# A change to a kernel

A Trainium2 kernel in raw Bass. Each change is traced through the code before it is run; then its result is given, and at the end why.

## The inputs

From the reference program:

~~~python
D_MODEL = 1024
BATCH = 1
SEQ = 1024
DEPTH = 1
DEC_BATCH = 8
DEC_SEQ = 4
PAST_LEN = 1024
PAGE_SIZE = 128
POOL_WIDTH = D_MODEL // 2
POOL_WINDOWS = (2, 4, 8, 16)
POOL_GROUP = POOL_WIDTH // len(POOL_WINDOWS)
POOL_HIST = max(POOL_WINDOWS) - 1
ATTN_WIDTH = D_MODEL - POOL_WIDTH
HEAD_DIM = 64
N_HEADS = ATTN_WIDTH // HEAD_DIM
IDX_HEADS = 4
IDX_DIM = 64
TOPK_MAX = 256
Q_BLOCK = 128
D_FF = 4 * D_MODEL
NORM_EPS = 1e-6
NEG_INF = -1e30
IN_SPLITS = (POOL_WIDTH, ATTN_WIDTH, ATTN_WIDTH, ATTN_WIDTH,
             IDX_HEADS * IDX_DIM, IDX_DIM, IDX_HEADS)
IN_WIDTH = sum(IN_SPLITS)
kernel_name = 'hymba_pool_dsa_hybrid_step'
_drawn_inputs = setup_inputs
def setup_inputs(seed: int = 0) -> dict:
    key = jax.random.key(seed)
    ks = jax.random.split(key, 20)
    n_pages = PAST_LEN // PAGE_SIZE
    n_used = DEC_BATCH * n_pages
    n_pool = (n_used * 5) // 4
    f32 = jnp.float32
    nrm = lambda k, s, sc=1.0: jax.random.normal(k, s, f32) * sc
    page_table = jax.random.permutation(ks[7], n_pool)[:n_used].reshape(DEC_BATCH, n_pages).astype(jnp.int32)
    return {
        'x_prompt': nrm(ks[0], (BATCH, SEQ, D_MODEL)),
        'x_sample': nrm(ks[1], (DEC_BATCH, DEC_SEQ, D_MODEL)),
        'cache_k': nrm(ks[2], (DEPTH, n_pool, PAGE_SIZE, N_HEADS, HEAD_DIM)),
        'cache_v': nrm(ks[3], (DEPTH, n_pool, PAGE_SIZE, N_HEADS, HEAD_DIM)),
        'cache_kidx': nrm(ks[4], (DEPTH, n_pool, PAGE_SIZE, IDX_DIM)),
        'state_pool': nrm(ks[5], (DEPTH, DEC_BATCH, POOL_HIST, POOL_WIDTH)),
        'page_table': page_table,
        'ln1': 1.0 + nrm(ks[8], (DEPTH, D_MODEL), 0.1),
        'w_in': nrm(ks[9], (DEPTH, D_MODEL, IN_WIDTH), D_MODEL ** -0.5),
        'w_pool': nrm(ks[10], (DEPTH, len(POOL_WINDOWS), POOL_GROUP, POOL_GROUP), POOL_GROUP ** -0.5),
        'pool_scale': 1.0 + nrm(ks[11], (DEPTH, POOL_WIDTH), 0.1),
        'w_out': nrm(ks[12], (DEPTH, D_MODEL, D_MODEL), D_MODEL ** -0.5),
        'ln2': 1.0 + nrm(ks[13], (DEPTH, D_MODEL), 0.1),
        'w_ff1': nrm(ks[14], (DEPTH, D_MODEL, D_FF), D_MODEL ** -0.5),
        'w_ff2': nrm(ks[15], (DEPTH, D_FF, D_MODEL), D_FF ** -0.5),
        'ln_f': 1.0 + nrm(ks[16], (D_MODEL,), 0.1),
    }
def setup_inputs(seed=0):
    import zlib
    import numpy as np
    out = dict(_drawn_inputs(seed))
    spreads = {}
    factors = {}
    for name, (base, spread) in spreads.items():
        noise = np.random.default_rng([zlib.crc32(name.encode()), seed]).standard_normal(out[name].shape)
        drawn = base * np.exp(spread * noise) if base else spread * noise
        out[name] = __import__('jax').numpy.asarray(drawn.astype(out[name].dtype))
    for name, factor in factors.items():
        out[name] = (out[name] * factor).astype(out[name].dtype)
    return out
~~~

## The kernel

This version passes the check below. Parts that the changes do not touch are left out, as marked.

~~~python
import concourse.bass as bass
from concourse import mybir
from contextlib import ExitStack
def hymba_pool_dsa_step(nc, x_prompt, x_sample, cache_k, cache_v, cache_kidx, state_pool, page_table,
                        ln1, w_in, w_pool, pool_scale, w_out, ln2, w_ff1, w_ff2, ln_f,
                        y_prompt, y_sample, k_prompt, v_prompt, kidx_prompt, pool_prompt,
                        k_sample, v_sample, kidx_sample, pool_sample):
    F = mybir.dt.float32
    R = mybir.dt.float32r
    I = mybir.dt.int32
    BF = mybir.dt.bfloat16
    U8 = mybir.dt.uint8
    ALU = mybir.AluOpType
    ACT = mybir.ActivationFunctionType
    P = 128
    NP, D = x_prompt.shape[1], x_prompt.shape[2]
    NB, TS = x_sample.shape[0], x_sample.shape[1]
    NS = NB * TS
    T = NP + NS
    KC = D // P
    H, DH = cache_k.shape[3], cache_k.shape[4]
    PAGE = cache_k.shape[2]
    NPG = page_table.shape[1]
    NPOOL = cache_k.shape[1]
    DI = cache_kidx.shape[3]
    AW = H * DH
    PW = state_pool.shape[3]
    HIST = state_pool.shape[2]
    IH = (w_in.shape[2] - PW - 3 * AW - DI) // (DI + 1)
    DFF = w_ff1.shape[2]
    EPS = 1e-6
    NEG = -1e30
    TOPK = min(256, NP // 4)
    NT = NP // P + 1
    QB = NP // P
    TG = [(0, 384), (384, 384), (768, T - 768)]
    TB = [(0, 4), (4, 8), (8, 9)]
    rows = [P] * (NT - 1) + [NS]
    SK = NPG * PAGE + NS
    G = 2
    BG = NB // G
    PS = 4
    HQ = H * TS
    first_ranked = TOPK // P
    ranked = list(range(first_ranked, QB))
    NR = len(ranked) + 1
    NA = 3
    search = ranked[:NR - 1 - NA] + [ranked[-1]] + ranked[NR - 1 - NA:-1] + [QB]
    ND = NR - NA
# ... lines 50 to 53 left out
    C4 = AW // P
    N_QI, N_KI, N_U, N_V, N_K, N_Q = 0, 2, 3, 3 + C4, 3 + 2 * C4, 3 + 3 * C4
    N_OUT = 3 + 4 * C4
    N_FF = N_OUT + KC
    FG = 4
    NG = DFF // (FG * P)
# ... lines 60 to 78 left out
    h_spill = nc.dram_tensor("h_spill", [NT, P, D], F, kind="Internal").ap()
    ctx = ExitStack()
    with ctx:
        base = (nc.sbuf_base + 31) // 32 * 32
        def at(name, off, shape, dt):
            return nc.alloc_sbuf_tensor_at(name, shape, dt, offset=base + off, align_bytes=16)
        A_X = 0
        A_Q = A_X + 2 * KC * T * 4
        A_K = A_Q + C4 * T * 4
        A_V = A_K + C4 * T * 4
        A_M = A_V + NT * AW * 4
        A_T = A_M + (moff[QB] + T) * 4
        A_W = A_T + KC * T * 4
        A_S = A_W + 6 * KC * P * 4
        XN = KC * T * 4
        def reg(name, off, n, dt=F):
            return at(name, off, [P, n], dt)
# ... lines 96 to 106 left out
        qT = at("qT", A_Q, [P, C4, T], F)
# ... lines 108 to 114 left out
        A_KT = A_V + (SK + 2 * IH * NB * (NS + TS)) * 4
# ... lines 116 to 121 left out
        SO = moff[QB]
# ... lines 123 to 127 left out
        RT = P * first_ranked
# ... lines 129 to 132 left out
        A_R = A_T + C4 * T * 4
        krow = at("krow", A_R, [P, 2, NT, P], F)
        pwork.append(at("pwork1", A_R + 2 * NT * P * 4, [P, 16 + T], F))
        A_U = A_R + 2 * NT * P * 4 + (16 + T) * 4
        UT = 16 + NS
# ... lines 138 to 146 left out
        prob = at("prob", A_T, [P, 3, NP], F)
        probT = at("probT", A_T + 3 * NP * 4, [P, 3, NP], F)
        PB = BG * AW * 4
# ... lines 150 to 165 left out
        WB = KC * P * 4
# ... lines 167 to 170 left out
        def sm(name, shape, dt=F):
            n = 4 if dt in (F, I) else 2
            size = n
            for s in shape[1:]:
                size *= s
            t = at(name, small[0], shape, dt)
            small[0] += (size + 15) // 16 * 16
            return t
        ident = sm("ident", [P, P])
# ... lines 180 to 209 left out
        den = sm("den", [P, 2, H])
        rden = sm("rden", [P, 2, H])
        assert base + small[0] <= nc.sbuf_usable_end, (base + small[0], nc.sbuf_usable_end)
        bank = [ctx.enter_context(nc.psum_tensor(f"bank{b}", [P, 512], F)) for b in range(8)]
        plan, uses = {}, [0] * 8
        def take(name, b):
            plan[name] = (b, uses[b])
            uses[b] += 1
# ... lines 218 to 221 left out
        def plan_proj(n):
            for g in range(3):
                take(("proj", n, g), 3 * (n % 2) + g)
        def plan_rows(n):
            for i in range(3):
                take(("rows", n, i), 6 + i % 2)
# ... lines 228 to 251 left out
        heads = [(j, h) for j in range(QB) for h in range(H)]
        def n_half(j):
            return (P * (j + 1) + 511) // 512
        def plan_qk(i):
            j, h = heads[i]
            for hf in range(n_half(j)):
                take(("qk", i, hf), 2 * (i % 2) + hf)
        def plan_pt(i):
            for hf in range(n_half(heads[i][0])):
                take(("pT", i, hf), 4 + hf)
        plan_qk(0)
        plan_qk(1)
        for i in range(len(heads)):
            plan_pt(i)
            if i + 2 < len(heads):
                plan_qk(i + 2)
            if heads[i][1] == H - 1:
                take(("o", heads[i][0]), 6 + heads[i][0] % 2)
        for g in range(G):
            for p in range(NPG):
                for j in range(BG):
                    take(("kT", g, p, j), 3 + j)
            for i in range(3):
                take(("sqk", g, i), i)
        for g in range(G):
            for i in range(3):
                take(("spT", g, i), 3 + i)
            if g == 0:
                for k in range(3):
                    take(("proj", N_OUT, k), 3 * (N_OUT % 2) + k)
            take(("so", g), 7 - g)
# ... lines 283 to 294 left out
        FPS = 6
# ... lines 296 to 300 left out
        def sem(name):
            return ctx.enter_context(nc.semaphore(name))
        full = [sem(f"bank{b}_full") for b in range(8)]
        free = [sem(f"bank{b}_free") for b in range(8)]
# ... lines 305 to 334 left out
        s_pad = sem("chunk_padding")
        s_hl = sem("hist_loaded")
        s_rc = sem("window_shares")
        s_ut = sem("u_rows")
        s_uw = sem("u_times_window")
        s_pw = sem("pool_steps")
        s_pooled = sem("pooled")
        s_pst = sem("pool_stored")
        s_phi = sem("pool_high")
        s_nm = sem("negated_max")
        s_exp = sem("exp_done")
        s_rd = sem("denominator")
        s_pn = sem("probabilities_scaled")
        s_on = sem("attention_rows")
        s_ohi = sem("attention_high")
        s_pg = [sem(f"page_loaded{s}") for s in range(PS)]
        s_watt = sem("w_att_loaded")
        s_pv = sem("page_used")
        s_zq = sem("zq_made")
        s_rep = sem("rep_made")
        s_wqp = sem("head_weights_part")
        s_sx = sem("sample_max")
        s_sT = sem("sample_columns")
        s_hx = [sem(f"x_again{t}") for t in range(NT)]
        s_hst = [sem(f"h_spilled{t}") for t in range(NT)]
# ... lines 360 to 365 left out
        def wait_full(eng, name):
            b, u = plan[name]
            eng.wait_ge(full[b], u + 1)
            return bank[b]
        def wait_evac(eng, name):
            b, u = plan[name]
            eng.wait_ge(free[b], u + 1)
        def begin(pe, name):
            b, u = plan[name]
            if u:
                pe.wait_ge(free[b], u)
            return bank[b]
        def fullof(name):
            return full[plan[name][0]]
        def freeof(name):
            return free[plan[name][0]]
        def w_load(sp, n):
            if n >= 2:
                sp.wait_ge(s_wlo, n - 1)
            dst = w_raw[n % 2][:, :].rearrange("p (k n) -> p k n", k=KC)
            if n < N_OUT:
                c0 = in_cols[n]
                w = min(P, w_in.shape[2] - c0)
                sp.dma_start(dst[:, :, 0:w], win[:, :, c0:c0 + w]).then_inc(s_w[n % 2], 16)
            else:
                c0 = P * (n - N_OUT)
                sp.dma_start(dst, wout[:, :, c0:c0 + P]).then_inc(s_w[n % 2], 16)
        ROUNDS = 31
        def rows_of(j):
            if j == QB:
                return score[0:NS, SO:SO + SK], NS, SK
            return score[:, moff[j]:moff[j + 1]], P, P * (j + 1)
        block = ctx.enter_context(nc.Block())
        @block.sync
        def _(sp):
# ... lines 401 to 406 left out
            def pages_in(dst, src, b, p, sem_):
                r = sp.value_load(pages[0:1, b * NPG + p:b * NPG + p + 1], min_val=0, max_val=NPOOL - 1)
                sp.dma_start(dst, src[bass.ds(r, 1)].rearrange("o t d -> (o t) d")).then_inc(sem_, 16)
# ... lines 410 to 424 left out
            def unit_load(i):
# ... lines 426 to 430 left out
                if i == 1:
                    wait_evac(sp, ("o", QB - 1))
                if PS <= i < PS + G * NPG:
                    wait_full(sp, ("kT", (i - PS) // NPG, (i - PS) % NPG, BG - 1))
# ... lines 435 to 450 left out
            def up_load(s, i, n0, back):
                n = n0 + i
                sp.wait_ge(s_wlo, n - 1 + 8 * back)
                dst = w_raw[n % 2][:, :].rearrange("p (k n) -> p k n", k=KC)
                sp.dma_start(dst, wf1[s, i]).then_inc(s_w[n % 2], 16)
            def down_load(s, i, n0, back):
                n = n0 + i
                sp.wait_ge(s_wlo, n - 1 + 8 * back)
                dst = w_raw[n % 2][:, :].rearrange("p (k n) -> p k n", k=FG)
                sp.dma_start(dst, wf2[s, i]).then_inc(s_w[n % 2], 16)
# ... lines 461 to 485 left out
            def split(n, last_use):
                pool.wait_ge(s_w[n % 2], 16 * (n // 2 + 1))
                if last_use is not None:
                    pool.wait_ge(*last_use)
                nc.gpsimd.tensor_tensor(w_hi[n % 2][:, :], w_raw[n % 2][:, :], zero_w, ALU.add).then_inc(s_whi, 1)
                pool.wait_ge(s_whi, n + 1)
                nc.gpsimd.tensor_tensor(w_lo[n % 2][:, :], w_raw[n % 2][:, :], w_hi[n % 2][:, :].bitcast(F),
                                        ALU.subtract).then_inc(s_wlo, 1)
            def proj_split(n):
                last = None
                if n >= 2:
                    b, u = plan[("proj", n - 2, 2)]
                    last = (full[b], u + 1)
                split(n, last)
# ... lines 500 to 583 left out
            def did(ins):
                ins.then_inc(s_pw, 1)
                step[0] += 1
# ... lines 587 to 631 left out
            def ff_split(n, last_use):
                pool.wait_ge(s_w[n[0] % 2], n[1])
                pool.wait_ge(*last_use)
                nc.gpsimd.tensor_tensor(w_hi[n[0] % 2][:, :], w_raw[n[0] % 2][:, :], zero_w, ALU.add).then_inc(s_whi, 1)
                pool.wait_ge(s_whi, n[2])
                nc.gpsimd.tensor_tensor(w_lo[n[0] % 2][:, :], w_raw[n[0] % 2][:, :],
                                        w_hi[n[0] % 2][:, :].bitcast(F), ALU.subtract).then_inc(s_wlo, 1)
            def block_no(n, r):
                return n, 16 * (n // 2 + 1) + 64 * r, n + 1 + 8 * r
            def up_last(i, r, base_):
                b = 3 * (i % 2) + 2
                return full[b], ff_base[b] + base_ + i // 2 + 1 + FPS * r
            def down_last(i, r, base_):
                return full[5], ff_base[5] + base_ + i + 1 + FPS * r
            def proj_last(n):
                b, u = plan[("proj", n, 2)]
                return full[b], u + 1
# ... lines 649 to 653 left out
            def step_split(n0, r, prev_down, base_):
                for i in range(FG):
                    if i < 2:
                        last = prev_down[i]
                    else:
                        last = up_last(i - 2, r, base_)
                    ff_split(block_no(n0 + i, r), last)
                for i in range(FG):
                    last = up_last(i + 2, r, base_) if i < 2 else down_last(i - 2, r, base_ + 2)
                    ff_split(block_no(n0 + FG + i, r), last)
# ... lines 664 to 672 left out
        def _(act):
# ... lines 674 to 704 left out
            def high(ln, gain, hi, i):
                a, b_ = TB[i]
                n = sum(rows[a:b_])
                if ln == 1 and i == 0:
                    act.wait_ge(s_const, 5 * 16)
                if ln == 1 and i == 0:
                    act.wait_ge(s_sq, nsq[0])
                for k in range(KC):
                    ps = wait_full(act, ("xT", ln, i, k))
                    nc.scalar.activation(hi[:, k, P * a:P * a + n], ps[:, 0:n], ACT.Identity,
                                         scale=gain[:, k:k + 1]).then_inc(s_hi, 1)
            def evac(name, dst, src):
                wait_full(act, name)
                nc.scalar.activation(dst, src, ACT.Copy).then_inc(freeof(name), 1)
            def proj_out(n, dst):
                for g, (t0, w) in enumerate(TG):
                    b = plan[("proj", n, g)][0]
                    evac(("proj", n, g), dst[:, t0:t0 + w], bank[b][:, 0:w])
            def rows_out(n, dst):
                for i, (a, b_) in enumerate(TB):
                    b = plan[("rows", n, i)][0]
                    if i < 2:
                        evac(("rows", n, i), dst[:, a:b_, :], bank[b][:, :].rearrange("p (t n) -> p t n", n=P))
                    else:
                        evac(("rows", n, i), dst[0:NS, NT - 1, :], bank[b][0:NS, 0:P])
# ... lines 730 to 790 left out
            def proj_count(n, dst):
                for g, (t0, w) in enumerate(TG):
                    b = plan[("proj", n, g)][0]
                    if N_U <= n < N_V:
                        c = n - N_U
                        wait_full(act, ("proj", n, g))
                        nc.scalar.activation(pooled[:, c, t0:t0 + w], bank[b][:, 0:w], ACT.Copy, scale=float(2 << c)).then_inc(s_uw, 1)
                    evac(("proj", n, g), dst[:, t0:t0 + w], bank[b][:, 0:w])
                    if g < 2 or n % 4 == 0:
                        count()
            def k_rows(c):
                if c >= 2:
                    act.wait_ge(s_krow[c % 2], (64 if c % 2 == 0 else 32))
                elif c == 0:
                    act.wait_ge(s_krow[0], 32)
                    act.wait_ge(s_wq, 1)
                rows_out(N_K + c, krow[:, c % 2])
                for i in range(3):
                    wait_evac(act, ("rows", N_K + c, i))
                act.dma_start(kp_o[:, :, P * c:P * c + P], krow[:, c % 2, 0:NT - 1, :]).then_inc(s_krow[c % 2], 16)
                act.dma_start(ks_o[:, P * c:P * c + P], krow[0:NS, c % 2, NT - 1, :]).then_inc(s_krow[c % 2], 16)
# ... lines 812 to 837 left out
                    act.wait_ge(s_acnt, NA * ROUNDS)
                proj_count(N_Q + c, qT[:, c, :])
                if c == 0:
                    k_rows(C4 - 1)
            act.wait_ge(s_psc, C4)
            for c in range(C4):
                for g, (t0, w) in enumerate(TG):
                    ps = wait_full(act, ("pool", c, g))
                    nc.scalar.activation(cc_hi[:, c, t0:t0 + w], ps[:, 0:w], ACT.Identity,
                                         scale=pscale[:, c:c + 1]).then_inc(s_phi, 1)
            def pT_out(i):
                j, h = heads[i]
                if n_half(j) == 2:
                    name = ("pT", i, 1)
                elif i % 2:
                    return
                else:
                    name = ("pT", i, 0)
                hf = name[2]
                w = min(512, P * (j + 1) - 512 * hf)
                evac(name, probT[:, i % 3, 512 * hf:512 * hf + w], bank[plan[name][0]][:, 0:w])
            def o_high(j):
                ps = wait_full(act, ("o", j))
                nc.scalar.activation(cc_hi[:, C4:KC, P * j:P * j + P], ps[:, :].rearrange("p (c n) -> p c n", n=P),
                                     ACT.Copy).then_inc(s_ohi, 1)
            def exp_(i):
                j, h = heads[i]
                act.wait_ge(s_nm, i + 1)
                nc.scalar.activation(prob[:, i % 3, 0:P * (j + 1)], prob[:, i % 3, 0:P * (j + 1)], ACT.Exp,
                                     bias=nmx[:, i % 4:i % 4 + 1], scale=DH ** -0.5,
                                     accum_out=den[:, j % 2, h:h + 1]).then_inc(s_exp, 1)
            exp_(0)
            exp_(1)
            for i in range(len(heads)):
                j, h = heads[i]
                pT_out(i)
                if i + 2 < len(heads):
                    exp_(i + 2)
                if h == 2 and j >= 1:
                    o_high(j - 1)
            o_high(QB - 1)
            wait_full(act, ("o", QB - 1))
            act.wait_ge(s_store, 2 * 16)
            def s_exp_(g):
                act.wait_ge(s_nm, len(heads) + g + 1)
                nc.scalar.activation(sprob[:, g, :], sprob[:, g, :], ACT.Exp, bias=nmx[:, g:g + 1], scale=DH ** -0.5,
                                     accum_out=den[:, g, 0:1]).then_inc(s_exp, 1)
            for g in range(G):
                for p in range(NPG):
                    i = g * NPG + p
                    for j in range(0, BG, 2):
                        name = ("kT", g, p, j)
                        evac(name, pageT[:, i % 2, j], bank[plan[name][0]][:, :].rearrange("p (c n) -> p c n", n=PAGE))
# ... lines 891 to 893 left out
            def spT_out(g):
                for i in (0, 2):
                    name = ("spT", g, i)
                    if i < 2:
                        evac(name, sprobT[:, g, 4 * i:4 * i + 4, :], bank[plan[name][0]][:, :].rearrange("p (t n) -> p t n", n=P))
                    else:
                        evac(name, sprobT[0:NS, g, NPG, :], bank[plan[name][0]][0:NS, 0:P])
            def soT_out(g):
                name = ("soT", g)
                ps = wait_full(act, name)
                for c in range(C4):
                    for u in range(2):
                        src = ps[:, :].rearrange("p (c j h q) -> p c j h q", c=C4, j=BG, h=H)
                        dst = sampT[DH * u:DH * u + DH, c, BG * TS * g:BG * TS * (g + 1)]
                        nc.scalar.activation(dst.rearrange("p (j q) -> p j q", j=BG),
                                             src[DH * u:DH * u + DH, c, :, 2 * c + u, :], ACT.Copy).then_inc(
                                                 freeof(name) if 2 * c + u == 2 * C4 - 1 else s_sT, 1)
            spT_out(0)
# ... lines 912 to 942 left out
            def down_done(base_, r):
                return full[5], ff_base[5] + base_ + FPS * r
# ... lines 945 to 960 left out
        def _(dve):
            nrs, nms = [0], [0]
            def scale(ln, src, i):
# ... lines 964 to 970 left out
                def step(ins):
                    ins.then_inc(s_rs, 1)
                    nrs[0] += 1
                    dve.wait_ge(s_rs, nrs[0])
# ... lines 975 to 979 left out
                for t in range(a, b_):
# ... lines 981 to 988 left out
                    else:
                        nc.vector.tensor_scalar(v, v, nrm[0:rows[t], 4, t:t + 1], None, ALU.mult).then_inc(s_xsc, 1)
            def low(ln, gain, hi, lo, i):
                a, b_ = TB[i]
                n = sum(rows[a:b_])
                for k in range(KC):
                    name = ("xT", ln, i, k)
                    dve.wait_ge(s_hi, (ln - 1) * len(TB) * KC + i * KC + k + 1)
                    nc.vector.scalar_tensor_tensor(lo[:, k, P * a:P * a + n], bank[k][:, 0:n], gain[:, k:k + 1],
                                                   hi[:, k, P * a:P * a + n].bitcast(F), ALU.mult,
                                                   ALU.subtract).then_inc(freeof(name), 1)
# ... lines 1000 to 1055 left out
            def step(ins):
                ins.then_inc(s_bs, 1)
                steps[0] += 1
            def after(n):
                if steps[0] > n:
                    dve.wait_ge(s_bs, steps[0] - n)
# ... lines 1062 to 1074 left out
            for i in range(NR - 1, -1, -1):
                v, r, n = rows_of(search[i])
                step(nc.vector.tensor_scalar(v, v, sgn[0:r, i:i + 1], None, ALU.mult))
                if i == ND:
                    after(0)
                    nc.vector.tensor_scalar(lack[:, :], sgn[:, :], 0.0, None, ALU.mult).then_inc(s_cand, 1)
            before = steps[0]
            per = ND + 3
            dve.wait_ge(s_cand, 1)
            def search_round(it, last):
                def done(n):
                    dve.wait_ge(s_bs, it * per + (before + n))
# ... lines 1087 to 1100 left out
                done(ND + 2)
                nc.vector.tensor_scalar(bit_f[:, :], bit_f[:, :], 0.5, None, ALU.mult).then_inc(s_bs, 1)
                nc.vector.tensor_tensor(cand[:, :], cand[:, :], delta[:, :], ALU.bitwise_xor).then_inc(s_cand, 1)
            with dve.Fori(0, ROUNDS - 1) as it:
# ... lines 1105 to 1135 left out
            def mask(j, part):
                i = search.index(j)
                v, r, n = rows_of(j)
                after(0)
                if part == 0:
                    if j > ranked[0]:
                        dve.wait_ge(s_mask, j - ranked[0])
                    step(nc.vector.tensor_scalar(flag[0:r, 0:n], v, thr[0:r, i:i + 1], 0.0, ALU.is_gt, ALU.add,
                                                 accum_out=cnt[0:r, i:i + 1]))
                    step(nc.vector.tensor_scalar(eq[0:r, 0:n], v, thr[0:r, i:i + 1], None, ALU.is_equal))
                if part == 1:
                    step(nc.vector.tensor_scalar(need[0:r, i:i + 1], cnt[0:r, i:i + 1], -1.0, float(TOPK), ALU.mult, ALU.add))
                    step(nc.vector.tensor_tensor_scan(cum[0:r, 0:n], eq[0:r, 0:n], eq[0:r, 0:n], 0.0, ALU.add, ALU.max))
                if part == 2:
                    step(nc.vector.scalar_tensor_tensor(cum[0:r, 0:n], cum[0:r, 0:n], need[0:r, i:i + 1], eq[0:r, 0:n],
                                                        ALU.is_le, ALU.mult))
                if part == 3:
                    step(nc.vector.tensor_tensor(cum[0:r, 0:n], cum[0:r, 0:n], flag[0:r, 0:n], ALU.add))
                if part == 4:
                    nc.vector.tensor_scalar(v, cum[0:r, 0:n], -NEG, NEG, ALU.mult, ALU.add).then_inc(s_mask, 1)
            for part in range(5):
                mask(ranked[0], part)
            for c in range(C4):
                for g, (t0, w) in enumerate(TG):
                    name = ("pool", c, g)
                    dve.wait_ge(s_phi, 3 * c + g + 1)
                    nc.vector.scalar_tensor_tensor(cc_lo[:, c, t0:t0 + w], bank[plan[name][0]][:, 0:w], pscale[:, c:c + 1],
                                                   cc_hi[:, c, t0:t0 + w].bitcast(F), ALU.mult,
                                                   ALU.subtract).then_inc(freeof(name), 1)
            dve.wait_ge(s_mask01, 2 * first_ranked)
            dve.wait_ge(s_krow[0], 6 * 16)
            dve.wait_ge(s_krow[1], 4 * 16)
            def masked(name, dst, mask, w, m):
                ps = wait_full(dve, name)
                nc.vector.tensor_tensor_reduce(out=dst, in0=ps[:, 0:w], in1=mask, scale=1.0, scalar=-3.0e38,
                                               op0=ALU.add, op1=ALU.max, accum_out=m).then_inc(freeof(name), 1)
            def logits(i):
                j, h = heads[i]
                if h == 0 and j in ranked:
                    dve.wait_ge(s_mask, j - ranked[0] + 1)
                if i >= 3:
                    wait_full(dve, ("pT", i - 3, n_half(heads[i - 3][0]) - 1))
                for hf in range(n_half(j)):
                    w = min(512, P * (j + 1) - 512 * hf)
                    c = moff[j] + 512 * hf
                    masked(("qk", i, hf), prob[:, i % 3, 512 * hf:512 * hf + w], score[:, c:c + w], w,
                           mx[:, i % 4, hf:hf + 1])
                for hf in range(n_half(j)):
                    wait_evac(dve, ("qk", i, hf))
                if n_half(j) == 2:
                    nc.vector.tensor_scalar(nmx[:, i % 4:i % 4 + 1], mx[:, i % 4, 0:1], mx[:, i % 4, 1:2], -DH ** -0.5,
                                            ALU.max, ALU.mult).then_inc(s_nm, 1)
                else:
                    nc.vector.tensor_scalar(nmx[:, i % 4:i % 4 + 1], mx[:, i % 4, 0:1], -DH ** -0.5, None,
                                            ALU.mult).then_inc(s_nm, 1)
            def pT_out(i):
                j, h = heads[i]
                if n_half(j) == 1 and i % 2 == 0:
                    return
                w = min(512, P * (j + 1))
                name = ("pT", i, 0)
                ps = wait_full(dve, name)
                nc.vector.tensor_copy(probT[:, i % 3, 0:w], ps[:, 0:w]).then_inc(freeof(name), 1)
            rds = [0]
            def shares(i):
                j, h = heads[i]
                dve.wait_ge(s_exp, i + 1)
                nc.vector.reciprocal(rden[:, j % 2, h:h + 1], den[:, j % 2, h:h + 1]).then_inc(s_rd, 1)
                rds[0] += 1
                dve.wait_ge(s_rd, rds[0])
                v = prob[:, i % 3, 0:P * (j + 1)]
                nc.vector.tensor_scalar(v, v, rden[:, j % 2, h:h + 1], None, ALU.mult).then_inc(s_pn, 1)
            def o_low(j):
                name = ("o", j)
                dve.wait_ge(s_ohi, j + 1)
                nc.vector.tensor_tensor(cc_lo[:, C4:KC, P * j:P * j + P],
                                        bank[plan[name][0]][:, :].rearrange("p (c n) -> p c n", n=P),
                                        cc_hi[:, C4:KC, P * j:P * j + P].bitcast(F), ALU.subtract).then_inc(freeof(name), 1)
            logits(0)
            logits(1)
            shares(0)
            for i in range(len(heads)):
                j, h = heads[i]
                pT_out(i)
                if i + 1 < len(heads):
                    shares(i + 1)
                if i + 2 < len(heads):
                    logits(i + 2)
                if h == 4 and j >= 1:
                    o_low(j - 1)
                if h < 5 and j + ranked[0] + 1 <= QB:
                    mask(j + ranked[0] + 1, h)
            o_low(QB - 1)
            def s_logits(g):
                for i in range(3):
                    w = 512 if i < 2 else NS
                    masked(("sqk", g, i), sprob[:, g, 512 * i:512 * i + w], zero[:, 0:1].broadcast_to([P, w]), w,
                           mx[:, g, i:i + 1])
                for i in range(3):
                    wait_evac(dve, ("sqk", g, i))
                nc.vector.reduce_max(mx[:, 2 + g, 0:1], mx[:, g, 0:3], mybir.AxisListType.X).then_inc(s_sx, 1)
                dve.wait_ge(s_sx, g + 1)
                nc.vector.tensor_scalar(nmx[:, g:g + 1], mx[:, 2 + g, 0:1], -DH ** -0.5, None, ALU.mult).then_inc(s_nm, 1)
            dve.wait_ge(s_store, 2 * 16)
            for g in range(G):
                for p in range(NPG):
                    i = g * NPG + p
                    for j in range(1, BG, 2):
                        name = ("kT", g, p, j)
                        ps = wait_full(dve, name)
                        nc.vector.tensor_copy(pageT[:, i % 2, j], ps[:, :].rearrange("p (c n) -> p c n", n=PAGE)).then_inc(freeof(name), 1)
                    if g == 1 and p == 0:
                        s_logits(0)
            s_logits(1)
            for g in range(G):
                name = ("spT", g, 1)
                ps = wait_full(dve, name)
                nc.vector.tensor_copy(sprobT[:, g, 4:8, :], ps[:, :].rearrange("p (t n) -> p t n", n=P)).then_inc(freeof(name), 1)
                dve.wait_ge(s_exp, len(heads) + g + 1)
                nc.vector.reciprocal(rden[:, g, 0:1], den[:, g, 0:1]).then_inc(s_rd, 1)
                rds[0] += 1
                dve.wait_ge(s_rd, rds[0])
            for g in range(G):
                ps = wait_full(dve, ("so", g))
                if g:
                    wait_full(dve, ("soT", g - 1))
                nc.vector.tensor_scalar(sorow[:, :], ps[:, :], rden[:, g, 0:1], None, ALU.mult).then_inc(freeof(("so", g)), 1)
            def residual(i):
                for t in range(*TB[i]):
                    dve.wait_ge(s_hx[t], 16)
                    for k in range(2):
                        name = ("hrow", t, k)
                        ps = wait_full(dve, name)
                        v = hrow[0:rows[t], t, 512 * k:512 * k + 512]
                        nc.vector.tensor_tensor(v, ps[0:rows[t], :], v, ALU.add).then_inc(freeof(name), 1)
                        if t == NT - 1:
                            wait_evac(dve, name)
                            ps = wait_full(dve, ("smp", k))
                            nc.vector.tensor_tensor(v, ps[0:rows[t], :], v, ALU.add).then_inc(freeof(("smp", k)), 1)
            residual(0)
            residual(1)
# ... lines 1277 to 1298 left out
            def ff_sum(base_, r):
                for m in range(KC):
                    for g, (t0, w) in enumerate(TG):
                        b = 3 * (m % 2) + g
                        dve.wait_ge(full[b], ff_base[b] + base_ + m // 2 + 1 + FPS * r)
                        v = acc[:, m, t0:t0 + w]
                        nc.vector.tensor_tensor(v, bank[b][:, 0:w], v, ALU.add).then_inc(free[b], 1)
# ... lines 1306 to 1315 left out
            def last_residual(i):
                for t in range(*TB[i]):
                    dve.wait_ge(s_yl[t], 16)
                    for k in range(2):
                        name = ("yT", t, k)
                        ps = wait_full(dve, name)
                        v = hres[0:rows[t], t, 512 * k:512 * k + 512]
                        nc.vector.tensor_tensor(v, ps[0:rows[t], :], v, ALU.add).then_inc(freeof(name), 1)
            last_residual(0)
            last_residual(1)
# ... lines 1326 to 1330 left out
        def _(pe):
            pe.wait_ge(s_ident, 6 + IH)
            def mm(out, lhsT, rhs, start, stop):
                return nc.tensor.matmul(out, lhsT, rhs, start=start, stop=stop)
            def norm_T(ln, src):
                for i, (a, b_) in enumerate(TB):
                    pe.wait_ge(s_xsc, (ln - 1) * NT + b_)
                    for k in range(KC):
                        ps = begin(pe, ("xT", ln, i, k))
                        for t in range(a, b_):
                            last = nc.tensor.transpose(ps[:, P * (t - a):P * (t - a) + rows[t]],
                                                       src[0:rows[t], t, P * k:P * k + P], ident[0:rows[t], 0:rows[t]])
                        last.then_inc(full[k], 1)
            def three(ps, a_hi, a_lo, b_hi, b_lo, first, end):
                mm(ps, a_hi, b_hi, first, False)
                mm(ps, a_hi, b_lo, False, False)
                return mm(ps, a_lo, b_hi, False, end)
            def proj(n, hi, lo, ln):
                pe.wait_ge(s_wlo, n + 1)
                wh = w_hi[n % 2][:, :].rearrange("p (k n) -> p k n", k=KC)
                wl = w_lo[n % 2][:, :].rearrange("p (k n) -> p k n", k=KC)
                for g, (t0, w) in enumerate(TG):
                    if n == 0:
                        wait_evac(pe, ("xT", 1, g, KC - 1))
                    ps = begin(pe, ("proj", n, g))
                    for k in range(KC):
                        last = three(ps[:, 0:w], wh[:, k, :], wl[:, k, :], hi[:, k, t0:t0 + w], lo[:, k, t0:t0 + w],
                                     k == 0, k == KC - 1)
                    last.then_inc(fullof(("proj", n, g)), 1)
            def to_rows(n, src):
                for g in range(3):
                    wait_evac(pe, ("proj", n, g))
                for i, (a, b_) in enumerate(TB):
                    ps = begin(pe, ("rows", n, i))
                    for t in range(a, b_):
                        last = nc.tensor.transpose(ps[0:rows[t], P * (t - a):P * (t - a) + P],
                                                   src[:, P * t:P * t + rows[t]], ident[:, :])
                    last.then_inc(fullof(("rows", n, i)), 1)
            norm_T(1, xrow)
            pe.wait_ge(s_hl, 16)
# ... lines 1371 to 1378 left out
            def kidx_T(b):
                ps = begin(pe, ("kidxT", b))
                for q in range(NPG // 2):
                    last = nc.tensor.transpose(ps[:, PAGE * q:PAGE * q + PAGE],
                                               kidx_rows[:, b, 2 * q:2 * q + 2, :].rearrange("p u d -> p (u d)"),
                                               ident[:, :])
                last.then_inc(fullof(("kidxT", b)), 1)
            pe.wait_ge(s_kl, 16 * NB * NPG)
            pe.wait_ge(s_zqi, 5)
# ... lines 1388 to 1404 left out
            for j, h, hf, c, w in scored:
# ... lines 1406 to 1408 left out
                mm(ps[:, 0:w], qst[:, 0, h, t0:t0 + P], kst[:, c:c + w], True, False)
                mm(ps[:, 0:w], qst[:, 1, h, t0:t0 + P], kst[:, c:c + w], False, True).then_inc(fullof(name), 1)
            for i in range(3):
                wait_evac(pe, ("ssc", i))
            for i in range(3):
                w = 512 if i < 2 else NS
                ps = begin(pe, ("ssum", i))
                mm(ps[0:NS, 0:w], hsum[:, :], srel[:, 512 * i:512 * i + w], True, True).then_inc(fullof(("ssum", i)), 1)
            def u_rows(c):
                for g in range(3):
                    wait_evac(pe, ("proj", N_U + c, g))
                ps = begin(pe, "utail") if c == 0 else bank[plan["utail"][0]]
                last = nc.tensor.transpose(ps[0:UT, P * c:P * c + P], chunk[c][:, 16 + T - UT:16 + T], ident[:, :])
                last.then_inc(s_ut if c < C4 - 1 else fullof("utail"), 1)
            for n in range(3, N_OUT):
                proj(n, xn_hi, xn_lo, 1)
# ... lines 1425 to 1430 left out
            for c in range(C4):
                pe.wait_ge(s_pooled, c + 1)
                for g, (t0, w) in enumerate(TG):
                    name = ("pool", c, g)
                    ps = begin(pe, name)
                    mm(ps[:, 0:w], wpool[:, c, :], pooled[:, c, t0:t0 + w], True, True).then_inc(fullof(name), 1)
            def qk(i):
                j, h = heads[i]
                r0 = DH * (h % 2)
                for hf in range(n_half(j)):
                    w = min(512, P * (j + 1) - 512 * hf)
                    ps = begin(pe, ("qk", i, hf))
                    mm(ps[:, 0:w], qT[r0:r0 + DH, h // 2, P * j:P * j + P],
                       kT[r0:r0 + DH, h // 2, 512 * hf:512 * hf + w], True, True).then_inc(fullof(("qk", i, hf)), 1)
            def p_T(i):
                j, h = heads[i]
                pe.wait_ge(s_pn, i + 1)
                for hf in range(n_half(j)):
                    ps = begin(pe, ("pT", i, hf))
                    for k in range(4 * hf, min(4 * hf + 4, j + 1)):
                        last = nc.tensor.transpose(ps[:, P * (k - 4 * hf):P * (k - 4 * hf) + P],
                                                   prob[:, i % 3, P * k:P * k + P], ident[:, :])
                    last.then_inc(fullof(("pT", i, hf)), 1)
            def pv(i):
                j, h = heads[i]
                ps = begin(pe, ("o", j)) if h == 0 else bank[plan[("o", j)][0]]
                for u in range(2):
                    for hf in range(n_half(j)):
                        wait_evac(pe, ("pT", i + u, hf))
                for k in range(j + 1):
                    for u in range(2):
                        last = mm(ps[DH * u:DH * u + DH, P * (h // 2):P * (h // 2) + P],
                                  vrow[:, k, DH * (h + u):DH * (h + u) + DH], probT[:, (i + u) % 3, P * k:P * k + P],
                                  k == 0, k == j)
                if h == H - 2:
                    last.then_inc(fullof(("o", j)), 1)
            for c in range(C4):
                for g in range(3):
                    wait_evac(pe, ("proj", N_Q + c, g))
            for i in range(3):
                wait_evac(pe, ("rows", N_V + C4 - 1, i))
            qk(0)
            qk(1)
            for i in range(len(heads)):
                j, h = heads[i]
                p_T(i)
                if i + 2 < len(heads):
                    qk(i + 2)
                if i % 2:
                    pv(i - 1)
            pe.wait_ge(s_rep, G * H)
            pe.wait_ge(s_mask, NR)
            def page_T(i):
                g, p = i // NPG, i % NPG
                pe.wait_ge(s_pg[i % PS], 16 * BG * (i // PS + 1))
                for j in range(BG):
                    ps = begin(pe, ("kT", g, p, j))
                    for c in range(C4):
                        last = nc.tensor.transpose(ps[:, P * c:P * c + P], page[i % PS][:, j, P * c:P * c + P], ident[:, :])
                    last.then_inc(fullof(("kT", g, p, j)), 1)
            def sqk(i):
                g, p = i // NPG, i % NPG
                b = p // 4
# ... lines 1494 to 1521 left out
            def sp_T(g):
                pe.wait_ge(s_exp, len(heads) + g + 1)
                for i in range(3):
                    ps = begin(pe, ("spT", g, i))
                    for t in range(4 * i, min(4 * i + 4, NPG + 1)):
                        n = P if t < NPG else NS
                        last = nc.tensor.transpose(ps[0:n, P * (t - 4 * i):P * (t - 4 * i) + P],
                                                   sprob[:, g, P * t:P * t + n], ident[:, :])
                    last.then_inc(fullof(("spT", g, i)), 1)
            def s_pv_(i):
                g, p = i // NPG, i % NPG
# ... lines 1533 to 1543 left out
                if p == NPG - 1:
                    for j in range(BG):
                        last = mm(ps[HQ * j:HQ * j + HQ, :], sprobT[0:NS, g, NPG, HQ * j:HQ * j + HQ],
                                  vrow[0:NS, NT - 1, :], False, True)
                    last.then_inc(fullof(name), 1)
            def so_T(g):
                wait_evac(pe, ("so", g))
                ps = begin(pe, ("soT", g))
                for c in range(C4):
                    last = nc.tensor.transpose(ps[:, P * c:P * c + P], sorow[:, P * c:P * c + P], ident[:, :])
                last.then_inc(fullof(("soT", g)), 1)
            def out_proj(n):
                pe.wait_ge(s_wlo, n + 1)
                wh = w_hi[n % 2][:, :].rearrange("p (k n) -> p k n", k=KC)
                wl = w_lo[n % 2][:, :].rearrange("p (k n) -> p k n", k=KC)
                for g, (t0, w) in enumerate(TG):
# ... lines 1560 to 1565 left out
                    for k in range(KC):
                        last = three(ps[:, 0:w], wh[:, k, :], wl[:, k, :], cc_hi[:, k, t0:t0 + w], cc_lo[:, k, t0:t0 + w],
                                     k == 0, k == KC - 1)
                    last.then_inc(fullof(("proj", n, g)), 1)
            sp_T(0)
            for k in range(KC):
# ... lines 1572 to 1582 left out
            for i in range(2):
                ps = begin(pe, ("smp", i))
                for c in range(C4):
                    last = mm(ps[0:NS, :], sampT[:, c, :], w_att[:, c, 512 * i:512 * i + 512], c == 0, c == C4 - 1)
                last.then_inc(fullof(("smp", i)), 1)
            for g in range(3):
                wait_evac(pe, ("proj", N_FF - 1, g))
            for t in range(NT):
                for i in range(2):
                    ps = begin(pe, ("hrow", t, i))
                    for k in range(4):
                        last = nc.tensor.transpose(ps[0:rows[t], P * k:P * k + P],
                                                   oT[:, 4 * i + k, P * t:P * t + rows[t]], ident[:, :])
                    last.then_inc(fullof(("hrow", t, i)), 1)
            norm_T(2, hrow)
            def up(n0, base_, r, first=False):
# ... lines 1599 to 1646 left out
_INS = ['x_prompt', 'x_sample', 'cache_k', 'cache_v', 'cache_kidx', 'state_pool', 'page_table', 'ln1', 'w_in', 'w_pool',
        'pool_scale', 'w_out', 'ln2', 'w_ff1', 'w_ff2', 'ln_f']
def kernel(**inputs):
# ... lines 1650 to 1655 left out
    for name in _INS:
        a = _np.ascontiguousarray(inputs[name])
        arrays[f"in_{name}_dram"] = a
        args.append(nc.dram_tensor(f"in_{name}_dram", a.shape, _mybir.dt.from_np(a.dtype), kind="ExternalInput").ap())
    xp, xs = inputs['x_prompt'].shape, inputs['x_sample'].shape
    depth, heads, dh = inputs['cache_k'].shape[0], inputs['cache_k'].shape[3], inputs['cache_k'].shape[4]
# ... lines 1662 to 1666 left out
    for i, shape in enumerate(outs):
        args.append(nc.dram_tensor(f"out_{i}_dram", shape, _mybir.dt.float32, kind="ExternalOutput").ap())
# ... lines 1669 to 1672 left out
~~~

## The check

Each version is built for the chip and then run in the instruction-level simulator with its race detector on. The run must end, and the outputs must be finite and agree with the reference within bounds. A version can fail by a data race, a semaphore race, a deadlock, NaN or inf, wrong values, a read of memory that it has not written, or a refusal by the build. The simulator fills memory that was never written with NaN and refuses most reads of bytes that still belong to an earlier tile.

## Change 1, to the kernel above

~~~diff
--- before.py
+++ after.py
@@ -267,6 +267,7 @@
                 plan_qk(i + 2)
             if heads[i][1] == H - 1:
                 take(("o", heads[i][0]), 6 + heads[i][0] % 2)
+                take(("share", heads[i][0]), 7 - heads[i][0] % 2)
         for g in range(G):
             for p in range(NPG):
                 for j in range(BG):
@@ -344,7 +345,6 @@
         s_nm = sem("negated_max")
         s_exp = sem("exp_done")
         s_rd = sem("denominator")
-        s_pn = sem("probabilities_scaled")
         s_on = sem("attention_rows")
         s_ohi = sem("attention_high")
         s_pg = [sem(f"page_loaded{s}") for s in range(PS)]
@@ -847,17 +847,16 @@
                                          scale=pscale[:, c:c + 1]).then_inc(s_phi, 1)
             def pT_out(i):
                 j, h = heads[i]
-                if n_half(j) == 2:
-                    name = ("pT", i, 1)
-                elif i % 2:
-                    return
-                else:
-                    name = ("pT", i, 0)
-                hf = name[2]
-                w = min(512, P * (j + 1) - 512 * hf)
-                evac(name, probT[:, i % 3, 512 * hf:512 * hf + w], bank[plan[name][0]][:, 0:w])
+                for hf in range(n_half(j)):
+                    name = ("pT", i, hf)
+                    w = min(512, P * (j + 1) - 512 * hf)
+                    evac(name, probT[:, i % 3, 512 * hf:512 * hf + w], bank[plan[name][0]][:, 0:w])
+            def share_out(j):
+                name = ("share", j)
+                evac(name, qT[:, :, P * j:P * j + P], bank[plan[name][0]][:, :].rearrange("p (c n) -> p c n", n=P))
             def o_high(j):
-                ps = wait_full(act, ("o", j))
+                act.wait_ge(s_on, j + 1)
+                ps = bank[plan[("o", j)][0]]
                 nc.scalar.activation(cc_hi[:, C4:KC, P * j:P * j + P], ps[:, :].rearrange("p (c n) -> p c n", n=P),
                                      ACT.Copy).then_inc(s_ohi, 1)
             def exp_(i):
@@ -873,8 +872,11 @@
                 pT_out(i)
                 if i + 2 < len(heads):
                     exp_(i + 2)
+                if h == 0 and j >= 1:
+                    share_out(j - 1)
                 if h == 2 and j >= 1:
                     o_high(j - 1)
+            share_out(QB - 1)
             o_high(QB - 1)
             wait_full(act, ("o", QB - 1))
             act.wait_ge(s_store, 2 * 16)
@@ -1188,23 +1190,17 @@
                 else:
                     nc.vector.tensor_scalar(nmx[:, i % 4:i % 4 + 1], mx[:, i % 4, 0:1], -DH ** -0.5, None,
                                             ALU.mult).then_inc(s_nm, 1)
-            def pT_out(i):
-                j, h = heads[i]
-                if n_half(j) == 1 and i % 2 == 0:
-                    return
-                w = min(512, P * (j + 1))
-                name = ("pT", i, 0)
-                ps = wait_full(dve, name)
-                nc.vector.tensor_copy(probT[:, i % 3, 0:w], ps[:, 0:w]).then_inc(freeof(name), 1)
             rds = [0]
-            def shares(i):
-                j, h = heads[i]
-                dve.wait_ge(s_exp, i + 1)
-                nc.vector.reciprocal(rden[:, j % 2, h:h + 1], den[:, j % 2, h:h + 1]).then_inc(s_rd, 1)
+            def o_share(j):
+                wait_full(dve, ("o", j))
+                name = ("share", j)
+                wait_evac(dve, name)
+                o = bank[plan[("o", j)][0]][:, :].rearrange("p (c n) -> p c n", n=P)
+                nc.vector.tensor_tensor(o, o, qT[:, :, P * j:P * j + P], ALU.mult).then_inc(s_on, 1)
+            def denominators(j):
+                dve.wait_ge(s_exp, H * (j + 1))
+                nc.vector.reciprocal(rden[:, j % 2, :], den[:, j % 2, :]).then_inc(s_rd, 1)
                 rds[0] += 1
-                dve.wait_ge(s_rd, rds[0])
-                v = prob[:, i % 3, 0:P * (j + 1)]
-                nc.vector.tensor_scalar(v, v, rden[:, j % 2, h:h + 1], None, ALU.mult).then_inc(s_pn, 1)
             def o_low(j):
                 name = ("o", j)
                 dve.wait_ge(s_ohi, j + 1)
@@ -1213,18 +1209,19 @@
                                         cc_hi[:, C4:KC, P * j:P * j + P].bitcast(F), ALU.subtract).then_inc(freeof(name), 1)
             logits(0)
             logits(1)
-            shares(0)
             for i in range(len(heads)):
                 j, h = heads[i]
-                pT_out(i)
-                if i + 1 < len(heads):
-                    shares(i + 1)
+                if h == H - 1:
+                    denominators(j)
+                if h == 1 and j >= 1:
+                    o_share(j - 1)
                 if i + 2 < len(heads):
                     logits(i + 2)
                 if h == 4 and j >= 1:
                     o_low(j - 1)
                 if h < 5 and j + ranked[0] + 1 <= QB:
                     mask(j + ranked[0] + 1, h)
+            o_share(QB - 1)
             o_low(QB - 1)
             def s_logits(g):
                 for i in range(3):
@@ -1444,7 +1441,7 @@
                        kT[r0:r0 + DH, h // 2, 512 * hf:512 * hf + w], True, True).then_inc(fullof(("qk", i, hf)), 1)
             def p_T(i):
                 j, h = heads[i]
-                pe.wait_ge(s_pn, i + 1)
+                pe.wait_ge(s_exp, i + 1)
                 for hf in range(n_half(j)):
                     ps = begin(pe, ("pT", i, hf))
                     for k in range(4 * hf, min(4 * hf + 4, j + 1)):
@@ -1464,6 +1461,14 @@
                                   k == 0, k == j)
                 if h == H - 2:
                     last.then_inc(fullof(("o", j)), 1)
+            def spread(j):
+                pe.wait_ge(s_rd, j + 1)
+                ps = begin(pe, ("share", j))
+                for h in range(H):
+                    r = DH * (h % 2)
+                    last = mm(ps[r:r + DH, P * (h // 2):P * (h // 2) + P],
+                              rden[:, j % 2, h:h + 1].broadcast_to([P, DH]), ident[:, :], True, True)
+                last.then_inc(fullof(("share", j)), 1)
             for c in range(C4):
                 for g in range(3):
                     wait_evac(pe, ("proj", N_Q + c, g))
@@ -1476,8 +1481,11 @@
                 p_T(i)
                 if i + 2 < len(heads):
                     qk(i + 2)
+                if h == 0 and j >= 1:
+                    spread(j - 1)
                 if i % 2:
                     pv(i - 1)
+            spread(QB - 1)
             pe.wait_ge(s_rep, G * H)
             pe.wait_ge(s_mask, NR)
             def page_T(i):
~~~

### Trace

1. Hunks in diff order:
- Plan: `take(("share", j), 7 - j % 2)`, on banks 6/7.
- `s_pn` is deleted.
- ACT: `pT_out` evacuates every half; new `share_out` writes `qT[:, :, P*j:P*j+P]`; `o_high` waits on `s_on`. `share_out` is called at h==0 and after the loop.
- DVE: `pT_out` and `shares` are removed; `denominators` (den, rden, `s_rd`) and `o_share` (o bank, qT, `s_on`) are added, called at h==7, at h==1 and at the end.
- PE: `p_T` waits on `s_exp`; new `spread` writes the share bank, called at h==0 and at the end.

2. Values. Unnormalised exp goes through the transposes and `pv`, so bank o(j) holds partition 64u+d, column 128*(h//2)+q. `spread` gives out[m,n] = sum over k of rden[k,h]*ident[k,n] = rden[n,h], at rows 64*(h%2) and columns 128*(h//2). For h=5 that is rows 64..127, columns 256..383, exactly where `pv` puts head 5. The product in `o_share` is therefore o/den per query. The maximum is subtracted in exp and each causal row has its maximum among its columns, so den is at least about 1: no inf.

3. Operands. `rden[:, j%2, h:h+1].broadcast_to([P, DH])` is a [128,64] fp32 stationary with step 0, a free-dimension step only; `ident` is fp32, N=128, and 4*128 columns fill one bank. Eight matmuls with start=True in a bank: the Trainium skill's PSUM page says `first_mm` clears bits of the bank's quadrants and not data. Each is a one-matmul group, so finished columns keep their data. `o_share` has one PSUM input (o) and one SBUF input (qT), writing fp32 to PSUM. The PSUM page's limit of one PSUM tensor input is met. `share_out` reads PSUM and writes SBUF on ACT, which is allowed.

4. Bank counts. Takes give bank 6: o0, share1, o2, share3, o4, share5, o6, share7; bank 7: share0, o1, share2, o3, share4, o5, share6, o7. Does PE issue them in that order? Bank 7: spread(0) at i=8, then pv(8) at i=9 begins o1; spread(2) at i=24; pv(24) at i=25 begins o3. Bank 6: pv(0) at i=1, spread(1) at i=16, pv(16) at i=17, and last spread(7) after the loop. The orders agree. `so` then takes bank 7 for g=0 after o7, and bank 6 for g=1 after share7 and the `kT` tenants that follow it there; `begin` uses the new counts. Increments of `free` come from ACT (share) and DVE (o), but each next tenant begins only after the preceding free, so no count can be met by another increment.

5. Deadlock, j=1, i=8. PE: p_T(8) needs `s_exp` 9; qk(10) needs the evacuation of qk(8); spread(0) needs `s_rd` 1, from DVE at i=7. DVE at i=7 waits `s_exp` 8: exp_(7), which ACT issues at i=5 and which needs logits(7), DVE i=5. ACT i=8: pT_out(8), exp_(10) (logits(10) comes at DVE i=8), then share_out(0). DVE i=9: o_share(0) waits full o0 (PE i=7) and share 0's evacuation: all earlier. ACT i=10: o_high(0) needs `s_on` 1 from DVE i=9. DVE i=12: o_low(0) frees bank 6. PE i=16: spread(1) needs that. No cycle. PE at i=9, pv(8), begins o1 on bank 7 after share_out(0), ACT i=8; `pv` also waits both pT evacuations, ACT i=8 and 9, and neither depends on pv(8).

6. The end. After i=63 PE does spread(7): `s_rd` 8 from DVE i=63, and bank 6 freed by o_low(6) at DVE i=60. ACT then share_out(7), o_high(7); DVE o_share(7), o_low(7). `o_high` waits `s_on` 8, which o_share(7) supplies. `wait_full(act, ("o", 7))` is already met. `rds` stands at 8, and the sample loop waits for 9 and 10, matching.

7. Removed waits: is `prob[i%3]` still safe? logits(i) waits the last half of pT(i-3) full; p_T(i-3) had waited `s_exp` i-2, so both exp(i-3) and the transpose are done. `nmx[i%4]`: logits(i) overwrites what exp(i-4) read; that same chain implies `s_exp` at least i-2, covering it. `probT[i%3]`: pT_out(i) follows the full of p_T(i). For i=9 the reader of slot 0 index 6 is pv(6), issued at PE i=7 before p_T(9); for i=8 it is index 5, pv(4) at PE i=5. The TensorE page says matmuls start and complete in program order, so the full implies that the reads ended.

8. den and rden reuse. Does exp_(16) overwrite `den[:,0,0]` before denominators(0) reads it? ACT issues exp_(16) at i=14, after share_out(0) at i=8, which waited a bank full that followed `s_rd` 1: ordered. denominators(2) rewrites `rden[:,0]` at DVE i=23, after o_share(0) waited for the share's evacuation, which follows spread(0)'s reading. All eight den columns of j are written under `s_exp` 8(j+1) before the read. Sample writes to den by `s_exp_` come after share_out(7), and rden's after o_share(7).

9. qT reuse. Is `qT[:, :, 128j..]` still wanted when share_out(j) writes? The last reader is qk(8j+7), issued at PE i=8j+5, before spread(j), whose full ACT waits for. qk of j+1 reads other columns. `o_share` waits the evacuation before reading. Sample columns 1024..1055 are untouched. A later load into these bytes would matter: unit 1 and on wait the evacuation of o(7), after o_share(7). Unit 0's wait and address, and the w_att load, lie in omitted lines (unit_load among them), so nothing is claimed of them.

10. PSUM collisions and same-engine reads. o_share(j) uses bank 6+j%2 while PE fills o(j+1) in the other; spread(j+1) into o(j)'s bank waits o_low(j). ACT's o_high follows `s_on`, DVE's o_low follows `s_ohi`, so ACT and DVE take turns, and DVE's read after its own write is ordered through ACT. ACT now evacuates bank 4 for every i and bank 5 where there are two halves; DVE only waits on them.

11. Names. `s_on` was declared before and has no printed use; `s_pn` has no remaining printed use. Whether omitted lines name either cannot be read here.

12. Weighing. No printed line produces a fault. The riskiest new access is share_out's write into qT, closed by PE's order (qk(8j+7) before spread(j)) and by `evac`'s wait on the full; the read is closed by `wait_evac(dve, name)`. The residual risk is an omitted load over qT's bytes and the broadcast stationary operand. The forecast is a pass.

Verdict before the run: it passes the check (chance of passing: 84 in 100).

### Result

The version passed the check.

## Why change 1 passed

A near version was refused by the build:

~~~text
AssertionError: matmul: the stationary operand (lhsT) lowers to [[16, 128], [1, 2], [0, 64]], which must be a [K, M] pattern with exactly one free dimension (got 3 dims including the partition dim); slice or rearrange lhsT so its free dims merge (the compiler back end: "RHS AP can only have one free dimension")
  line 1327, in hymba_pool_dsa_step: @block.tensor
  line 1484, in _: spread(j - 1)
  line 1468, in spread: last = mm(ps[:, P * c:P * c + P],
  line 1331, in mm: return nc.tensor.matmul(out, lhsT, rhs, start=start, stop=stop)
~~~

From that version to this one:

~~~diff
--- before.py
+++ after.py
@@ -1465,7 +1465,8 @@
                 pe.wait_ge(s_rd, j + 1)
                 ps = begin(pe, ("share", j))
-                for c in range(C4):
-                    last = mm(ps[:, P * c:P * c + P],
-                              rden[:, j % 2, 2 * c:2 * c + 2].unsqueeze(2).broadcast_to([P, 2, DH]), ident[:, :], True, True)
+                for h in range(H):
+                    r = DH * (h % 2)
+                    last = mm(ps[r:r + DH, P * (h // 2):P * (h // 2) + P],
+                              rden[:, j % 2, h:h + 1].broadcast_to([P, DH]), ident[:, :], True, True)
                 last.then_inc(fullof(("share", j)), 1)
             for c in range(C4):
~~~

The stationary operand of `spread` is where the build could most easily have refused the change. The message states the rule: lhsT must be a [K, M] pattern "with exactly one free dimension". The near version passed `rden[:, j % 2, 2 * c:2 * c + 2].unsqueeze(2).broadcast_to([P, 2, DH])`, which lowers to `[[16, 128], [1, 2], [0, 64]]`: steps 1 and 0 cannot merge, so two free dims remain. This version slices one head, `rden[:, j % 2, h:h + 1].broadcast_to([P, DH])`, likely one free dim of step 0 and count 64, and issues eight matmuls into `ps[r:r + DH, ...]` instead of four of full height.

The values agree: head h fills rows `DH * (h % 2)` on and columns `P * (h // 2)` on, the places where `pv` puts that head, and `ident` as moving operand gives rden[n,h] there.

Ordering holds by printed waits. `begin(pe, ("share", j))` waits for the bank's former tenant; `wait_evac(dve, name)` puts `o_share` after the copy into `qT`; `act.wait_ge(s_on, j + 1)` puts `o_high` after the scaling. The columns of `qT` overwritten were last read by qk(8j+7), issued on PE before `spread(j)`; the TensorE page says matmuls complete in program order.

On a chip. No chip run of this version is shown, and a pass in the simulator leaves that open.

The trace in hindsight. The forecast was right. Step 3 came nearest to the deciding point: it called the stationary "a free-dimension step only". That is true, but the refused version's steps 1 and 0 were free-dimension steps only as well, so it is not the property the message demands; the trace did not name the one-free-dimension rule, and step 12 still left "the broadcast stationary operand" as a doubt. The result settles that doubt for the build. It also settles, for this run in the simulator, the doubts over `qT`'s bytes (step 9) and over omitted uses of `s_pn` (step 11).

Steps 9 and 11 rested on left-out lines and said so. Recounted: the bank 6/7 sequence, `s_rd` at 8 before the sample rounds, and the i=7 to i=12 walk stand.

To carry over. When a matmul's stationary operand becomes a broadcast view, write out its lowered pattern and check that its free dims merge into exactly one; a stepped dim followed by a step-0 dim does not.
